# A change to a kernel

A Trainium2 kernel in Tile. Each change is traced through the code before it is run; then its result is given, and at the end why.

## The inputs

From the reference program:

~~~python
D_MODEL = 1024
BATCH = 1
SEQ = 512
DEPTH = 2
GRID_W = 64
CTX_LEN = 256
ATTN_HEADS = 4
ATTN_HEAD_DIM = 64
ATTN_V_DIM = 2 * ATTN_HEAD_DIM
ATTN_WIDTH = ATTN_HEADS * ATTN_V_DIM
QK_WIDTH = ATTN_HEADS * 2 * ATTN_HEAD_DIM
POOL_WINDOWS = (2, 4, 8, 16)
POOL_WIDTH = D_MODEL // 4
POOL_GROUP = POOL_WIDTH // len(POOL_WINDOWS)
CONV_WIDTH = D_MODEL // 4
CONV_KERNEL = 31
CONV_PAD = CONV_KERNEL // 2
MIX_WIDTH = ATTN_WIDTH + POOL_WIDTH + CONV_WIDTH
IN_WIDTH = 2 * QK_WIDTH + ATTN_WIDTH + POOL_WIDTH + 2 * CONV_WIDTH
SPLITS = (QK_WIDTH, 2 * QK_WIDTH, 2 * QK_WIDTH + ATTN_WIDTH,
          2 * QK_WIDTH + ATTN_WIDTH + POOL_WIDTH,
          2 * QK_WIDTH + ATTN_WIDTH + POOL_WIDTH + CONV_WIDTH)
FFN_HIDDEN = ((8 * D_MODEL + 3 * 256 - 1) // (3 * 256)) * 256
ROPE_THETA = 10000.0
EPS = 1e-6
BLOCK_Q = 128
DEPTH_2 = 1
V_HEAD_DIM = 128
QK_NOPE_DIM = 128
QK_ROPE_DIM = 64
Q_LORA_RANK = 256
KV_LORA_RANK = 256
MLA_HEADS = D_MODEL // (2 * V_HEAD_DIM)
def setup_inputs(seed=0):
    out = dict(first_inputs(seed))
    for name, value in second_inputs(seed + 1).items():
        if name != "x":
            out[name + "_2"] = value
    return out
def setup_inputs(seed=0):
    import zlib
    import numpy as np
    out = dict(_drawn_inputs(seed))
    spreads = {}
    factors = {'b_mod': 3.061,
     'norm1_g': 8.0,
     'q_norm_g': 8.0,
     'k_norm_g': 8.0,
     'lambda_q1': 6.71,
     'lambda_k1': 8.0,
     'lambda_q2': 27.064,
     'lambda_k2': 2.846,
     'subln_g': 46.277,
     'pool_scale': 8.0,
     'conv_dw_b': 64.0,
     'conv_ln_g': 64.0,
     'conv_ln_b': 64.0,
     'norm2_g': 6.446,
     'ctx_2': 6.376,
     'c_ctx_2': 2.701,
     'b_mod_2': 2.929,
     'g_norm_mix_2': 4.187,
     'g_norm_ffn_2': 16.298,
     'g_q_norm_2': 24.841,
     'w_uq_2': 3.503,
     'g_kv_norm_2': 24.499,
     'lb_fwd_2': 8.0,
     'lb_bwd_2': 8.0,
     'g_hgrn_norm_2': 44.445}
    for name, (base, spread) in spreads.items():
        noise = np.random.default_rng([zlib.crc32(name.encode()), seed]).standard_normal(out[name].shape)
        drawn = base * np.exp(spread * noise) if base else spread * noise
        out[name] = __import__('jax').numpy.asarray(drawn.astype(out[name].dtype))
    for name, factor in factors.items():
        out[name] = (out[name] * factor).astype(out[name].dtype)
    return out
~~~

## The kernel

This version passes the check below. Parts that the changes do not touch are left out, as marked.

~~~python
import math
from contextlib import ExitStack
import numpy as np
import concourse.bass as bass
import concourse.tile as tile
from concourse import mybir
from concourse._compat import with_exitstack
F32 = mybir.dt.float32
F32R = mybir.dt.float32r
I32 = mybir.dt.int32
AF = mybir.ActivationFunctionType
ALU = mybir.AluOpType
# ... lines 13 to 15 left out
NX = 512
NCX = 256
NT = NX + NCX
KD = D // 128
FF = 2816
NJ = FF // 128
# ... lines 22 to 57 left out
def _shape_constants():
# ... lines 59 to 70 left out
    same = (pp[:, None] // 64) == (pp[None, :] // 64)
# ... lines 72 to 76 left out
    L = 256
# ... lines 78 to 92 left out
def layout(inp):
# ... lines 94 to 160 left out
    for l in range(3):
        o[f"w_out{l}"] = np.stack([_ktile(wo[l][:, s * 256:(s + 1) * 256]) for s in range(4)])
        g, u = up[l]
        o[f"w_up{l}"] = np.stack([
            _ktile(np.concatenate([g[:, j * 128:j * 128 + 128], u[:, j * 128:j * 128 + 128]], 1)) for j in range(NJ)])
        parts = []
        for j0, jn, cn in DOWN[l]:
            for s in range(D // cn):
                parts.append(_ktile(dn[l][j0 * 128:(j0 + jn) * 128, s * cn:(s + 1) * cn]))
# ... lines 170 to 176 left out
class Weights:
# ... lines 178 to 180 left out
    def _load(self, spec):
# ... lines 182 to 185 left out
        if kind == "mod":
            raws = []
            for s in halves:
                raw = k.p_raw.tile([128, hn], F32, tag="raw", name="raw")
                nc.sync.dma_start(out=raw, in_=ap[:, s])
                raws.append(raw)
# ... lines 192 to 195 left out
        for s in halves:
            raw = k.p_raw.tile([128, hn], F32, tag="raw", name="raw")
            nc.sync.dma_start(out=raw, in_=ap[:, s])
            for q in (slice(0, hn // 2), slice(hn // 2, hn)):
                h = hi[:, s][:, q]
                nc.scalar.copy(out=h, in_=raw[:, q])
                nc.gpsimd.tensor_tensor(out=lo[:, s][:, q], in0=raw[:, q], in1=h.bitcast(F32), op=ALU.subtract)
        return hi, lo
    def next(self, key):
        while self.done < min(len(self.specs), self.used + 1 + self.ahead):
            self.q.append(self._load(self.specs[self.done][1:]))
            self.done += 1
        assert self.specs[self.used][0] == key, (self.specs[self.used][0], key)
        self.used += 1
        return self.q.pop(0)
class K:
# ... lines 212 to 220 stand in the diff
        mm(ps, lhsT=lh, rhs=rl, start=False, stop=False)
        return mm(ps, lhsT=ll, rhs=rh, start=False, stop=stop)
    def order(self, ins, after):
        self.tc.add_manual_dep(
            ins.ins, after.ins.name,
            mybir.DependencyInfo(mybir.DependencyClass.NoSync, mybir.DependencyReason.DATA), reason="bank")
    def pv(self, name, i=None, n=1):
        o, w = PV_OFF[name]
        if i is None:
            return self.PV[:, o:o + w]
        return self.PV[:, o + i:o + i + n]
    def ps(self, shape, tag="pj"):
        return self.p_ps.tile(shape, F32, tag=tag, name=tag, bufs=2)
    def any_ps(self, shape, tags=("pj", "ap")):
        self.bank = (getattr(self, "bank", 0) + 1) % len(tags)
        return self.ps(shape, tags[self.bank])
    def s2(self, shape, name="s2t"):
        return self.p_ps.tile(shape, F32, tag="s2", name=name, bufs=2)
    def tmp(self, tag, shape):
        return self.p_tmp.tile(shape, F32, tag=tag, name=tag, bufs={"nm": 2, "sq": 2, "ev": 2}.get(tag, 1))
    def small(self, shape, name="smallt"):
        return self.p_small.tile(shape, F32, tag="small", name=name)
# ... lines 243 to 253 left out
    def colsum(self, ps, chunks):
        nc = self.nc
        last = None
        for t in range(ps.shape[1]):
            for i, c in enumerate(chunks):
                j = nc.tensor.matmul(ps[:, t, :], lhsT=c[:, t * 128:t * 128 + 128], rhs=self.ones, start=i == 0, stop=i == len(chunks) - 1)
                if last is not None and i == 0:
                    self.order(j, last)
                last = j
    def rstd_rows(self, chunks, n, scale, r=None, tag="ap"):
        nt = n // 128
        ps = self.ps([128, nt, 128], tag)
        self.colsum(ps, chunks)
        y = self.rsqrt(ps[:, :, 0], scale, nt)
        if r is None:
            r = self.ps([128, n], tag)
        for t in range(nt):
            self.nc.tensor.transpose(r[:, t * 128:t * 128 + 128], y[:, t:t + 1].to_broadcast([128, 128]), self.ident)
        return r
    def split(self, hi, lo, src, lo_eng=None):
        self.nc.scalar.copy(out=hi, in_=src)
# ... lines 275 to 278 left out
    def mod_slot(self, l, s, tag="pj"):
        nc = self.nc
        if (l, s) == (2, 0):
            self.cond("c_2", "c_ctx_2")
        raw = [r.rearrange("p (k n) -> p k n", k=4) for r in self.WM.next(("mod", l, s))]
        ps = self.ps([128, 256], tag)
        for k in range(KD):
            g = 32 * (k % 4)
            nc.tensor.matmul(ps[g:g + 32], lhsT=self.cond_t[:, k, :], rhs=raw[k // 4][:, k % 4, :],
                             start=k < 4, stop=k >= 4, tile_position=(0, g))
        ev = self.tmp("ev", [128, 256])
        def post():
            nc.scalar.copy(out=ev, in_=ps)
        def post2():
            pt = self.ps([128, 2, 128], tag)
            for i in range(2):
                nc.tensor.transpose(pt[:, i, :], ev[:, i * 128:i * 128 + 128], self.ident)
            m = self.MOD[l][:, 2 * s:2 * s + 2, :]
            nc.vector.tensor_reduce(out=m, in_=pt.rearrange("p c (j r) -> p c r j", j=4)[:, :, 0:2, :], axis=AX.X, op=ALU.add)
            bc = lambda ap: ap.unsqueeze(2).to_broadcast([128, 2, 2])
            nc.vector.tensor_tensor(out=m, in0=m, in1=bc(self.pv(f"b_mod{l}", 2 * s, 2)), op=ALU.add)
            q = s // 4
# ... lines 301 to 307 stand in the diff
        n = NX if seg == "x" else NCX
        p = self.p_hx if seg == "x" else self.p_hc
        return [(p.tile([128, n], F32R, tag="h" + seg + "h", name="hh"), p.tile([128, n], F32R, tag="h" + seg + "l", name="hl"))
                for _ in range(KD)]
    def sumsq(self, chunks, n):
        nc = self.nc
        acc = self.tmp("rt", [128, n])
        for i, x in enumerate(chunks):
            sq = self.tmp("sq", [128, n]) if i else acc
            nc.scalar.activation(out=sq, in_=x, func=AF.Square)
            if i:
                nc.vector.tensor_tensor(out=acc, in0=sq, in1=acc, op=ALU.add)
        return acc
    def row_rms(self, x, last):
        nc = self.nc
        sq = []
        for k in range(KD):
            sq.append(self.p_u.tile([128, 256], F32, tag="s", name="s", bufs=8))
            nc.scalar.activation(out=sq[k], in_=x[:, k, :], func=AF.Square)
            if 0 < k < KD - 2 and not last:
                nc.gpsimd.tensor_tensor(out=sq[0], in0=sq[0], in1=sq[k], op=ALU.add)
        return self.rstd_rows(sq if last else [sq[0]] + sq[KD - 2:], 256, 1.0 / D)
# ... lines 330 to 348 left out
    def first_norm(self, xc, xt):
# ... lines 350 to 353 left out
        for x, _, _, _, rc in segs:
            sq = []
# ... lines 356 to 376 left out
    def proj_tm(self, w, ps, h, tok, co, n, kn=KD):
# ... lines 378 to 385 left out
    def proj_tm_group(self, w, ps, hx, hc, g, co=0, n=256, kn=KD):
        self.proj_tm(w, ps, hc if g == 0 else hx, 0 if g == 0 else (g - 1) * 256, co, n, kn)
    def wv(self, key, kn=KD):
# ... lines 389 to 391 left out
        if self.dbg is not None and name in self.dbg:
# ... lines 393 to 445 left out
    def pool_dst(self, l):
        for u in self.up:
            self.nc.gpsimd.memset(u, 0.0)
        def dst(ct, c, n, p):
            o = c + 8 if (l == 0 and c < NCX) else (c + 24 if l == 0 else c - NCX + 8)
            self.nc.scalar.copy(out=self.up[ct][:, o:o + n], in_=p)
        return dst
    def cc(self, c):
        return c if self.CW == NX + NCX + PAD and c < NCX else (c + PAD if self.CW != NX else c - NCX)
    def pool_mix(self, pa, l, ct):
# ... lines 456 to 458 left out
        for L in ([NCX] if l == 0 else []) + [NX]:
            segs.append((L, self.up[ct][:, o:o + L + 16], self.up[ct][:, o + 8:o + 8 + L]))
            o += L + 16
        def means():
            for L, u, v in segs:
                s = [None] * 4
                prev, ln = u, L + 16
                for i in range(2 if ct == 0 else 4):
# ... lines 467 to 469 left out
                    ln -= st
                    add(t[r, 0:ln], prev[r, 0:ln], prev[r, st:st + ln])
# ... lines 472 to 486 left out
        def weights():
            pw = self.tmp("ev", [128, 128])
            nc.sync.dma_start(out=pw, in_=self.I["poolw"][l][:, 128 * ct:128 * ct + 128])
            for L, _, v in segs:
# ... lines 491 to 497 stand in the diff
        m, u = mix[6 + ct][:, 0:W], self.uc[ct]
        acc = mix[3][:, 0:W]
# ... lines 500 to 513 left out
    def conv_ln(self, pa, l, mix, c, L):
# ... lines 515 to 517 left out
        tmp = [self.uc[ct][:, c0:c0 + L] for ct in range(2)]
        def mean():
# ... lines 520 to 525 left out
        def norm():
            r = self.rstd_rows(tmp, L, 1.0 / 256, tag="pj")
            for ct in range(2):
                s = tmp[ct]
                nc.vector.scalar_tensor_tensor(out=m[ct], in0=m[ct], scalar=self.pv(f"lng{l}", ct), in1=r, op0=ALU.mult, op1=ALU.mult)
# ... lines 531 to 537 stand in the diff
        def post():
            for j in range(2):
                self.nc.scalar.copy(out=vs[j][:, 2 * g:2 * g + 2, :], in_=ps[:, :, j * 128:j * 128 + 128])
        return post
    def qk_item(self, w, g, hx, hc, post):
# ... lines 543 to 550 stand in the diff
        fm = lambda n: [(n, ct, g) for ct in "01" for g in gr]
        tm = lambda n: [(n, g) for g in "012"]
        taps = [("t", ct, j) for ct in "01" for j in range(0, TAPS, 4)]
        mod = lambda n: [("m",)] * n
        def merge(*ls):
            out = list(ls[0])
            for extra in ls[1:]:
                n, k, r = len(out), 0, []
                for i, it in enumerate(out):
                    r.append(it)
                    while k < len(extra) * (i + 1) // n:
                        r.append(extra[k])
# ... lines 563 to 566 left out
        nm = self.MODS_MIX[l]
        return [
            [it for n in "gu" for it in fm(n) if it[2] != "2"] + [it for n in "gu" for it in fm(n) if it[2] == "2"] + q0 + v0,
            merge(tm("q1") + fm("p"), taps[:7], mod(nm[0])),
            merge(tm("v1") + tm("q2"), taps[7:], mod(nm[1])),
            merge(tm("q3") + [("pool", 0), ("pool", 1)] + [("ln", g) for g in ((0, 1) if l == 0 else (1,))], mod(nm[2])),
            merge([("sp", int(g), k) for g in gr for k in (0, 1)], mod(nm[3])),
# ... lines 574 to 591 stand in the diff
            for t in range(2):
                nc.gpsimd.tensor_tensor(out=y4[:, t], in0=q4[:, t], in1=g4.unsqueeze(2).to_broadcast([128, 2, 2, 64]), op=ALU.mult)
        else:
            tt = slice(2 * g - 2, 2 * g)
            t2 = self.tmp("sq", [128, 8, 64])
            f = lambda x: x.rearrange("p (a c) d -> p a c d", c=2)
            cgt = cg[:, tt].rearrange("p t a d -> p (t a) d").unsqueeze(2)
            sgt = sg[:, tt].rearrange("p t a d -> p (t a) d").unsqueeze(2)
            nc.gpsimd.tensor_tensor(out=f(y), in0=f(qn), in1=cgt.to_broadcast([128, 4, 2, 64]), op=ALU.mult)
            for e in range(2):
                nc.vector.tensor_tensor(
                    out=f(t2)[:, :, :, e::2], in0=f(qn)[:, :, :, 1 - e::2],
                    in1=sgt[:, :, :, e::2].to_broadcast([128, 4, 2, 32]), op=ALU.mult)
            nc.gpsimd.tensor_tensor(out=y, in0=y, in1=t2, op=ALU.add)
    def qk_turn(self, l, g, y, qk):
        nc = self.nc
        y4 = y.rearrange("p (t a c) d -> p t a c d", t=2, a=2)
        a0 = 1 if (l == 1 and g == 0) else 0
        pt = self.ps([128, 2, 256])
        for a in range(a0, 2):
            for t in range(2):
                nc.tensor.transpose(pt[:, a, t * 128:t * 128 + 128], y4[:, t, a].rearrange("p c d -> p (c d)"), self.ident)
        cs = slice(g * 256, g * 256 + 256)
        self.split(qk[:, a0:2, 0, cs], qk[:, a0:2, 1, cs], pt[:, a0:2])
    def softmax_exp(self, pa, s, nk, ss, tag, scale=1.0):
# ... lines 617 to 621 left out
        e = pa.tile([128, NT], F32, tag=tag, name="e", bufs=2)
        nc.scalar.activation(out=e[:, 0:nk], in_=s[:, 0:nk], func=AF.Exp, bias=nm, scale=scale, accum_out=ss)
        return e
    def pv_product(self, pa, e, nk, v, o, after):
# ... lines 626 to 629 left out
        for j0 in range(0, nj, step):
# ... lines 631 to 633 left out
            at = pa.tile([128, 3, 128], F32, tag="at", name="at", bufs=2)
            nc.scalar.copy(out=at[:, 0:step], in_=pt)
# ... lines 636 to 673 left out
        on = pa.tile([128, 2, 128], F32, tag="on", name="on", bufs=2)
# ... lines 675 to 681 left out
        for hd in range(4):
# ... lines 683 to 709 left out
    def ffn(self, l, pf, hx, hc, xt, xc, then, at=None):
# ... lines 711 to 775 left out
    def pool(self, name, bufs=1, side=None):
        return self.tc.tile_pool(name=name, bufs=bufs, side=side, reuse_waits="tile")
    def layer(self, l):
# ... lines 779 to 782 left out
        with self.pool(f"a{l}") as pa:
            self.uc = [pa.tile([128, self.CW + 2 * PAD], F32, tag="uc", name="uc", bufs=2) for ct in range(2)]
            tables = self.qk_tables(pa, l)
            with self.pool(f"mix{l}") as pmix:
# ... lines 787 to 797 left out
                v, qk, ws = [], [], {}
# ... lines 799 to 812 left out
                def issue(it):
                    name = it[0]
                    if name in self.SLOT and name not in ws:
                        ws[name] = self.wv(("in", l, self.SLOT[name]))
                        if name[0] == "v":
                            v.extend(pa.tile([128, 6, 128], F32, tag="v", name="v", bufs=3) for _ in range(2))
                        if name[0] == "q":
                            qk.append(pa.tile([128, 2, 2, NT], F32R, tag="qk", name="qk", bufs=2))
                    w = ws.get(name)
                    if name in dsts:
                        return self.fm_item(w, int(it[1]), seg[it[2]], dsts[name])
                    if name[0] == "v":
                        return self.v_item(w, int(it[1]), hx, hc, v[-2:])
                    if name[0] == "q":
                        return self.qk_item(w, int(it[1]), hx, hc, lambda g, ps, t=qk[-1]: self.qk_post(pa, l, g, ps, t, tables))
                    if name == "m":
                        return self.mod_slot(*self.mods.pop(0))
                    if name == "t":
                        def taps():
                            with self.tc.high_priority(-1500):
                                self.conv_taps(pa, l, mix, int(it[1]), it[2], min(it[2] + 4, TAPS))
                        return taps
                    if name == "pool":
# ... lines 836 to 845 stand in the diff
                cur, k = -1, 0
                for hd in self.attn(pa, l, qk, v, mix, lambda g: splits(g, (3,))):
                    if hd != cur:
                        run(win[cur + 1][k:] if cur >= 0 else ())
                        self.flush_items((f"q{hd}", f"v{hd // 2}"))
                        if hd == 3:
                            hm, hmc = self.new_h("x"), (self.new_h("c") if full else None)
                        cur, k, t = hd, 0, 0
                    t += 1
# ... lines 855 to 874 stand in the diff
        nc = self.nc
        sh = self.tmp("sq", [128, NX])
# ... lines 877 to 888 left out
    def lower_bounds(self, pb):
        nc = self.nc
        self.LB, self.OML = [], []
        for n in ("lbf", "lbb"):
            t = self.pv(n)
            a, b = t[:, 0:4], t[:, 4:8]
            mx = pb.tile([128, 4], F32, name="lbm" + n)
            e = pb.tile([128, 2, 4], F32, name="lbe" + n)
            lb = pb.tile([128, 4], F32, name="lb" + n)
            om = pb.tile([128, 4], F32, name="om" + n)
            nc.vector.tensor_tensor(out=mx, in0=a, in1=b, op=ALU.max)
            nc.vector.tensor_tensor(out=e[:, 0], in0=a, in1=mx, op=ALU.subtract)
            nc.vector.tensor_tensor(out=e[:, 1], in0=b, in1=mx, op=ALU.subtract)
            nc.scalar.activation(out=e, in_=e, func=AF.Exp)
            nc.vector.tensor_tensor(out=mx, in0=e[:, 0], in1=e[:, 1], op=ALU.add)
            nc.vector.reciprocal(out=mx, in_=mx)
            nc.vector.tensor_tensor(out=lb, in0=e[:, 0], in1=mx, op=ALU.mult)
            nc.vector.tensor_scalar(out=om, in0=lb, scalar1=-0.5, scalar2=0.5, op0=ALU.mult, op1=ALU.add)
            nc.vector.tensor_tensor(out=lb, in0=lb, in1=om, op=ALU.add)
            self.LB.append(lb)
            self.OML.append(om)
    def hgrn_items(self, pool, i, hx, hc, into):
        nc = self.nc
        both = [(CTX, NCX, hc), (LAT, NX, hx)]
        into["sig"], into["hq"] = [[], []], []
        ws = {}
        def weights(n):
# ... lines 916 to 918 left out
        def gate(d, j, k):
            if k == 0:
                into["sig"][d].append(pool.tile([128, NT], F32, tag="sig", name="sig", bufs=4))
            s, (c, n, h) = into["sig"][d][j], both[k]
            ps = self.ps([128, n])
            self.proj_fm(weights(d), j * 128, [(ps, h)])
            return lambda: nc.scalar.activation(out=s[:, c], in_=ps, func=AF.Tanh, scale=0.5)
        def value(g):
# ... lines 927 to 929 left out
            self.proj_tm_group(weights(2), ps, hx, hc, g)
            return lambda: nc.scalar.copy(out=into["v"][:, 2 * g:2 * g + 2, :], in_=ps)
        def query(j):
            q = pool.tile([128, NX], F32, tag="hq", name="hq", bufs=2)
            into["hq"].append(q)
            ps = self.ps([128, NX])
            self.proj_fm(weights(3), j * 128, [(ps, hx)])
            return lambda: nc.scalar.copy(out=q, in_=ps)
        return [[lambda d=d, j=j, k=k: gate(d, j, k) for j in range(2) for k in range(2)] for d in range(2)] + [
            [lambda g=g: value(g) for g in range(3)], [lambda j=j: query(j) for j in range(2)]]
    def hgrn_head(self, pg, hd, inp, out):
        nc = self.nc
        j = hd % 2
        cs = slice(j * 128, j * 128 + 128)
        sig, v, hq = inp["sig"], inp["v"], inp["hq"][j]
        states, qis = [], []
        for d in range(2):
            f = sig[d][j]
            nc.vector.tensor_scalar(out=f, in0=f, scalar1=self.OML[d][:, hd:hd + 1], scalar2=self.LB[d][:, hd:hd + 1], op0=ALU.mult, op1=ALU.add)
            kk = pg.tile([128, NT], F32, tag="g3", name="kk", bufs=3)
            nc.vector.tensor_scalar(out=kk, in0=f, scalar1=-1.0, scalar2=1.0, op0=ALU.mult, op1=ALU.add)
            nc.scalar.activation(out=f, in_=f, func=AF.Ln)
            b = pg.tile([128, NT], F32, tag="g3", name="b", bufs=3)
            if d == 0:
                nc.vector.tensor_tensor_scan(b, self.rst[:, 0:NT], f, 0.0, ALU.mult, ALU.add)
            else:
                nc.vector.tensor_tensor_scan(b[:, ::-1], self.rst[:, NT:0:-1], f[:, ::-1], 0.0, ALU.mult, ALU.add)
            b3 = b.rearrange("p (c t) -> p c t", t=64)
            ref = (31, 32)[d]
            end = (63, 0)[d]
            dec = pg.tile([128, 12, 1], F32, tag="dec", name="dec", bufs=2)
            nc.scalar.activation(out=dec, in_=b3[:, :, end:end + 1], func=AF.Exp)
            x3 = b3[:, 4:12]
            early, late = (slice(0, 32), slice(32, 64))[::1 if d == 0 else -1]
            c3 = lambda t: t.rearrange("p (c t) -> p c t", t=64)
            qe = pg.tile([128, NX], F32, tag="g2", name="qe", bufs=2)
            ek = pg.tile([128, NX], F32, tag="g2", name="ek", bufs=2)
            nc.vector.tensor_tensor(out=c3(qe), in0=x3, in1=x3[:, :, ref:ref + 1].to_broadcast([128, 8, 64]), op=ALU.subtract)
            nc.scalar.activation(out=ek, in_=qe, func=AF.Exp, scale=-1.0)
            nc.scalar.activation(out=qe, in_=qe, func=AF.Exp)
            for t, hs in ((self.KH[d], early), (self.KH[1 - d], late)):
                nc.gpsimd.tensor_tensor(out=c3(t)[:, :, hs], in0=c3(ek)[:, :, hs], in1=c3(kk)[:, 4:12, hs], op=ALU.mult)
            nc.vector.tensor_tensor(out=qe, in0=qe, in1=hq, op=ALU.mult)
            nc.scalar.copy(out=c3(self.QL[d])[:, :, late], in_=c3(qe)[:, :, late])
            qi = pg.tile([128, NX], F32, tag="qi", name="qi", bufs=2)
            nc.scalar.activation(out=qi, in_=b[:, LAT], func=AF.Exp)
            nc.gpsimd.tensor_tensor(out=qi, in0=qi, in1=hq, op=ALU.mult)
            qis.append(qi)
            nc.vector.tensor_tensor(out=f.rearrange("p (c t) -> p c t", t=64), in0=b3[:, :, end:end + 1].to_broadcast([128, 12, 64]), in1=b3, op=ALU.subtract)
            nc.scalar.activation(out=f, in_=f, func=AF.Exp)
            nc.vector.tensor_tensor(out=f, in0=f, in1=kk, op=ALU.mult)
            klt = pg.tile([128, 6, 128], F32, tag="g3", name="klt", bufs=3)
            for j0, jn in ((0, 4), (4, 2)):
                pt = self.ps([128, 4, 128], "ap")
                for jj in range(jn):
                    nc.tensor.transpose(pt[:, jj], f[:, (j0 + jj) * 128:(j0 + jj) * 128 + 128], self.ident)
                nc.scalar.copy(out=klt[:, j0:j0 + jn], in_=pt[:, 0:jn])
            pa = self.ps([128, 4, 128], "ap")
            for t in range(4):
                ts = slice(t * 128, t * 128 + 128)
                i0 = nc.tensor.matmul(pa[:, t], lhsT=self.KH[d][:, ts], rhs=qe[:, ts], start=True, stop=False)
                if t:
                    self.order(i0, last)
                last = nc.tensor.matmul(pa[:, t], lhsT=self.KH[1 - d][:, ts], rhs=self.QL[d][:, ts], start=False, stop=True)
            nc.vector.copy_predicated(self.AT[d].rearrange("p (a b) -> p a b", a=4), self.tri[:, d].unsqueeze(1).to_broadcast([128, 4, 128]), pa)
            order = list(range(12)) if d == 0 else [3, 2, 1, 0] + list(range(11, 3, -1))
            st = pg.tile([128, 8, 128], F32, tag="st", name="st", bufs=2)
            cur = None
            for g in range(2):
                pp = self.s2([128, 2, 4, 128])
                chunks = [c for c in order[6 * g:6 * g + 6] if c != order[-1]]
                for i, c in enumerate(chunks):
                    r = slice(64 * (c % 2), 64 * (c % 2) + 64)
                    nc.tensor.matmul(pp[:, c % 2, i // 2], lhsT=klt[r, c // 2], rhs=v[r, c // 2, cs], start=True, stop=True)
                for i, c in enumerate(chunks):
                    n = 6 * g + i + 1
                    p = pp[:, c % 2, i // 2]
                    dst = st[:, order[n] - 4] if n >= 4 else pg.tile([128, 128], F32, tag="stc", name="stc", bufs=2)
                    if cur is None:
                        nc.vector.tensor_copy(out=dst, in_=p)
                    else:
                        nc.vector.scalar_tensor_tensor(out=dst, in0=cur, scalar=dec[:, c], in1=p, op0=ALU.mult, op1=ALU.add)
                    cur = dst
            states.append(st)
        asum = pg.tile([128, 4, 128], F32, tag="g2", name="asum", bufs=2)
        nc.vector.tensor_tensor(out=asum.rearrange("p a b -> p (a b)"), in0=self.AT[0], in1=self.AT[1], op=ALU.add)
        po = self.ps([128, 4, 128], "ap")
        last = None
        for t in range(4):
            i0 = nc.tensor.matmul(po[:, t], lhsT=asum[:, t], rhs=v[:, t + 2, cs], start=True, stop=False)
            if last is not None:
                self.order(i0, last)
            for d in range(2):
                for hf in range(2):
                    c = 2 * t + hf
                    last = nc.tensor.matmul(po[64 * hf:64 * hf + 64, t], lhsT=qis[d][:, c * 64:c * 64 + 64], rhs=states[d][:, c],
                                            start=False, stop=d == 1, tile_position=(0, 64 * hf))
        sq = pg.tile([128, 4, 128], F32, tag="g2", name="hsq", bufs=2)
        nc.scalar.activation(out=sq, in_=po, func=AF.Square)
        ss = self.p_small.tile([128, 4], F32, tag="ss", name="ss", bufs=4)
        nc.vector.tensor_reduce(out=ss, in_=sq, axis=AX.X, op=ALU.add)
        r = self.rsqrt(ss, 1.0 / 128, 4)
        nc.vector.tensor_tensor(out=sq, in0=po, in1=r.unsqueeze(2).to_broadcast([128, 4, 128]), op=ALU.mult)
        pt = self.ps([128, 4, 128], "ap")
        for t in range(4):
            nc.tensor.transpose(pt[:, t], sq[:, t], self.ident)
        nc.vector.scalar_tensor_tensor(out=out, in0=pt.rearrange("p a b -> p (a b)"), scalar=self.GHH, in1=out, op0=ALU.mult, op1=ALU.mult)
    def block2_mix(self, pmix):
# ... lines 1038 to 1040 left out
        nc.gpsimd.tensor_scalar(out=self.GHH, in0=self.pv("ghn"), scalar1=0.5, scalar2=None, op0=ALU.mult)
        oml = [pmix.tile([128, NX], F32, name=f"oml{i}") for i in range(4)]
        ins = [{}, {}]
        items = self.hgrn_items(pmix, 0, hx, hc, ins[0])
        with self.pool("mla") as pm:
            self.mla(pm, oml, items)
        with self.pool("hgrn") as pg:
            self.tri = pg.tile([128, 2, 128], I32, name="tri")
            nc.sync.dma_start(out=self.tri.rearrange("p a b -> p (a b)"), in_=self.I["k_tri"])
            self.rst = pg.tile([128, NT + 1], F32, name="rst")
            nc.gpsimd.memset(self.rst, 1.0)
            nc.gpsimd.memset(self.rst[:, 0:NT + 1:64], 0.0)
            self.AT = [pg.tile([128, 512], F32, name=f"at{d}") for d in range(2)]
            self.KH = [pg.tile([128, NX], F32, name=f"kh{d}") for d in range(2)]
            self.QL = [pg.tile([128, NX], F32, name=f"ql{d}") for d in range(2)]
            for t in self.AT + self.KH + self.QL:
                nc.gpsimd.memset(t, 0.0)
            self.lower_bounds(pg)
            om = [pg.tile([128, NX], F32, name=f"om{i}") for i in range(4)]
            def gates(i):
                w = self.wv(("in2", 10 + i))
                for j in range(2):
                    self.push(self.out_gate(w, j, hx, om[2 * i + j]))
                self.flush_items()
            gates(0)
            with self.tc.high_priority(300):
                for hd in range(2):
                    self.hgrn_head(pg, hd, ins[0], om[hd])
            for it in sum(self.hgrn_items(pmix, 1, hx, hc, ins[1]), []):
                self.push(it())
            gates(1)
            hm = self.new_h("x")
            for hd in range(4):
                self.split(hm[hd][0], hm[hd][1], oml[hd])
            for hd in range(2):
                self.split(hm[4 + hd][0], hm[4 + hd][1], om[hd])
            for hd in range(2, 4):
                self.hgrn_head(pg, hd, ins[1], om[hd])
                self.split(hm[4 + hd][0], hm[4 + hd][1], om[hd])
        return hm
    def out_gate(self, w, j, hx, om):
        nc = self.nc
        ps = self.ps([128, NX])
        self.proj_fm(w, j * 128, [(ps, hx)])
        def post():
            nc.scalar.activation(out=om, in_=ps, func=AF.Tanh, scale=0.5)
            nc.vector.scalar_tensor_tensor(out=om, in0=om, scalar=1.0, in1=ps, op0=ALU.add, op1=ALU.mult)
        return post
    def mla(self, pm, out, fill):
        nc = self.nc
        hx, hc = self.hx, self.hc
        both = [(CTX, NCX, hc), (LAT, NX, hx)]
        tabs = pm.tile([128, 2, NX], F32, name="rope2")
# ... lines 1094 to 1096 left out
        kvn = [pair(NT, f"kvn{j}") for j in range(2)]
        qnn = [pair(NX, f"qnn{j}") for j in range(2)]
        kr = pair(NT, "kr")
        with self.pool("lat", side="right") as pl:
            ckv = [pl.tile([128, NT], F32, name=f"ckv{j}") for j in range(2)]
            kp = pl.tile([128, NT], F32, name="kp")
            cq = [pl.tile([128, NX], F32, name=f"cq{j}") for j in range(2)]
            def proj(w, co, t, c, n, h):
                ps = self.ps([128, n])
                self.proj_fm(w, co, [(ps, h)])
                self.push(lambda: nc.scalar.copy(out=t[:, c], in_=ps))
# ... lines 1108 to 1115 left out
            for j in range(2):
                proj(w, j * 128, cq[j], slice(0, NX), NX, hx)
            self.flush_items()
            with self.tc.high_priority(300):
                self.lora_norm(ckv, [(c, n) for c, n, _ in both], "gkv", kvn)
                self.lora_norm(cq, [(slice(0, NX), NX)], "gq", qnn)
                self.rope2(kp[:, LAT], kp[:, LAT], tabs)
                self.split(kr[0], kr[1], kp)
        for it in fill[0]:
            self.push(it())
# ... lines 1126 to 1128 left out
        with self.pool("mla2", side="right") as pr:
            vs, kns, qns, qrs, ws = {}, {}, {}, {}, {}
            def item_v(hd, g):
# ... lines 1132 to 1135 left out
                def post():
# ... lines 1137 to 1139 left out
            def item_k(hd, i):
                if i == 0:
                    kns[hd] = pair(NT, f"kn{hd}", "kn")
# ... lines 1143 to 1146 left out
            def item_q(hd):
                qns[hd] = pair(NX, f"qn{hd}", "qn")
                ps = self.ps([128, NX])
                self.proj_fm(ws[hd // 2][1], (hd % 2) * 128, [(ps, qnn)], kn=2)
                return lambda: self.split(qns[hd][0], qns[hd][1], ps)
            def item_r(hd):
                qr = qrs[hd] = pr.tile([128, NX], F32R, tag="qr", name="qr", bufs=2)
                ps = self.ps([128, NX])
                self.proj_fm(ws[hd // 2][1], 256 + (hd % 2) * 128, [(ps, qnn)], kn=2)
                def post():
                    q = self.tmp("nm", [128, NX])
                    nc.scalar.copy(out=q, in_=ps)
                    self.rope2(q, q, tabs)
                    nc.scalar.copy(out=qr, in_=q)
                    nc.vector.tensor_tensor(out=qr[64:128], in0=q[64:128], in1=qr[64:128].bitcast(F32), op=ALU.subtract)
                return post
            def head(hd):
# ... lines 1164 to 1166 left out
                for it in ([lambda g=g: item_v(hd, g) for g in range(3)] if hd % 2 == 0 else []) + [
                        lambda: item_r(hd), lambda: item_q(hd), lambda: item_k(hd, 0), lambda: item_k(hd, 1)]:
                    self.push(it(), f"mla{hd}")
            head(0)
            prev, k, n = None, 0, 0
            for hd in range(4):
                self.flush_items((f"mla{hd}",))
                for g in range(2):
                    for i in range(2):
                        if i == 0:
                            og = {n: self.p_small.tile([128, 2], F32, tag="g" + n, name=n, bufs=3) for n in ("r0", "ss")}
                        with self.tc.high_priority(300):
                            e = self.mla_scores(pm, g, i, kns[hd], qns[hd], qrs[hd], kr, og)
                            if prev is not None:
# ... lines 1181 to 1184 left out
                        k += 1
                        m = min(len(fill), len(fill) * k // 14)
# ... lines 1187 to 1192 stand in the diff
        nc = self.nc
        t = slice((2 * g + i) * 128, (2 * g + i) * 128 + 128)
        s = self.s2([128, 1024])
        for ks in (slice(0, 512), slice(512, NT)):
            self.mm3(s[:, ks], qn[0][:, t], qn[1][:, t], kn[0][:, ks], kn[1][:, ks], True, False)
            nc.tensor.matmul(s[:, ks], lhsT=qr[:, t], rhs=kr[0][:, ks], start=False, stop=False)
            nc.tensor.matmul(s[:, ks], lhsT=qr[:, t], rhs=kr[1][:, ks], start=False, stop=True)
        return self.softmax_exp(pm, s, NT, og["ss"][:, i:i + 1], "e0", 1.0 / math.sqrt(192.0))
    def mla_values(self, pm, hd, g, i, e, v, og, out):
# ... lines 1202 to 1205 left out
        og["last"] = self.pv_product(pm, e, NT, v, o[:, i], og["last"])
# ... lines 1207 to 1209 left out
        on = self.tmp("ev", [128, 2, 128])
        nc.vector.tensor_tensor(out=on, in0=o, in1=r.unsqueeze(2).to_broadcast([128, 2, 128]), op=ALU.mult)
# ... lines 1212 to 1214 left out
        nc.scalar.copy(out=out[hd][:, g * 256:g * 256 + 256], in_=pt)
    def load_x(self, pool, name, src, n, bufs=None):
# ... lines 1217 to 1220 left out
        nc, tc, I = self.nc, self.tc, self.I
        es = self.ctx
        con = es.enter_context(tc.tile_pool(name="con", bufs=1))
        self.p_raw = es.enter_context(tc.tile_pool(name="raw", bufs=4))
        self.p_w = es.enter_context(tc.tile_pool(name="w", bufs=2))
        self.p_tmp = es.enter_context(tc.tile_pool(name="tmp", bufs=2))
        self.p_small = es.enter_context(tc.tile_pool(name="small", bufs=4))
        self.p_hx = es.enter_context(tc.tile_pool(name="hx", bufs=KD))
        self.p_ps = es.enter_context(tc.tile_pool(name="ps", bufs=1, space=PSUM))
# ... lines 1230 to 1243 left out
        self.mods = [(l, s) for l in range(3) for s in (0, 4, 1, 5, 2, 6, 3, 7) + tuple(range(8, 24))]
# ... lines 1245 to 1317 left out
        I = self.I
        specs = []
        def std(key, ap, n=2048):
# ... lines 1321 to 1368 left out
def kernel(**inputs):
# ... lines 1370 to 1373 left out
    ins = {}
    for k in INPUTS:
        a = arrays[f"in_{k}"]
        ins[k] = nc.dram_tensor(f"in_{k}", a.shape, mybir.dt.from_np(a.dtype), kind="ExternalInput").ap()
# ... lines 1378 to 1383 left out
~~~

## The check

Each version is built for the chip and then run in the instruction-level simulator with its race detector on. The run must end, and the outputs must be finite and agree with the reference within bounds. A version can fail by a data race, a semaphore race, a deadlock, NaN or inf, wrong values, a read of memory that it has not written, or a refusal by the build. The simulator fills memory that was never written with NaN and refuses most reads of bytes that still belong to an earlier tile. Tile gives a tile its slot at its first write; tiles of one tag take their slots in the order in which the code first writes them, while other ready work may be reordered; a deadlock over slots is found when the kernel is built. The race detector takes semaphore waits and drains, with what follows from them, as order. Queue order serves between TensorE's matmuls and transposes, except in the row-tile case below; on another engine it does not order a compute instruction's write after an earlier compute instruction's read, whatever the distance. It also counts as data races, when nothing orders them, two engines on one PSUM bank and 32-partition quadrant, reads included; two matmuls from different row tiles of one tiling mode into one bank and quadrant; and two Pool instructions in which different Q7 cores both read or both write the same 16 partitions, the cores being counted from each operand's start partition. A wait on an engine's compute instruction covers its earlier compute instructions. Most reads of SBUF or PSUM bytes last written under another tensor's name are refused, padding included.

## Change 1, to the kernel above

~~~diff
--- before.py
+++ after.py
@@ -212,9 +212,10 @@
     def __init__(self, tc, ins, out, ctx, dbg=None, stop=None):
         self.tc, self.nc, self.I, self.out, self.ctx = tc, tc.nc, ins, out, ctx
         self.dbg, self.stop = dbg, stop
-        self.pending = []
+        self.pending, self.clock = [], 0.0
     def mm3(self, ps, lh, ll, rh, rl, start, stop, after=None):
         mm = self.nc.tensor.matmul
+        self.clock += 3 * max(rh.shape[-1], 256) / 2400
         i = mm(ps, lhsT=lh, rhs=rh, start=start, stop=False)
         if after is not None:
             self.order(i, after)
@@ -301,7 +302,7 @@
             if q in (1, 4):
                 g = bc(self.pv(f"n{1 if q == 1 else 2}g{l}", 2 * (s % 4), 2))
                 nc.vector.scalar_tensor_tensor(out=m, in0=m, scalar=1.0, in1=g, op0=ALU.add, op1=ALU.mult)
-        return post, post2
+        return [(0, post), (2, post2)]
     def modcol(self, l, q, k, ci):
         return self.MOD[l][:, 8 * q + k, ci:ci + 1]
     def new_h(self, seg):
@@ -491,7 +492,7 @@
                 ps = self.ps([128, L])
                 nc.tensor.matmul(ps, lhsT=pw, rhs=v, start=True, stop=True)
                 nc.scalar.activation(out=v, in_=ps, func=AF.Identity, scale=self.pv(f"pscale{l}", ct))
-        return means, weights
+        return [(0, means), (14, weights)]
     def conv_taps(self, pa, l, mix, ct, j0, j1):
         nc = self.nc
         W = self.CW
@@ -531,7 +532,7 @@
                 nc.scalar.activation(out=s, in_=m[ct], func=AF.Tanh, scale=0.5, bias=self.LNBH[:, ct:ct + 1])
                 nc.vector.tensor_scalar(out=s, in0=s, scalar1=0.5, scalar2=0.5, op0=ALU.mult, op1=ALU.add)
                 nc.vector.scalar_tensor_tensor(out=m[ct], in0=m[ct], scalar=self.pv(f"lnb{l}", ct), in1=s, op0=ALU.add, op1=ALU.mult)
-        return mean, norm
+        return [(0, mean), (5, norm)]
     def v_item(self, w, g, hx, hc, vs):
         ps = self.ps([128, 2, 256])
         self.proj_tm_group(w, ps, hx, hc, g)
@@ -543,8 +544,8 @@
         ps = self.ps([128, 2, 256])
         self.proj_tm_group(w, ps, hx, hc, g)
         return post(g, ps)
-    MODS_MIX = [(0, 8, 10, 2), (4, 8, 10, 4)]
-    MODS_FFN = [[1] * 6 + [0] * (NJ - 6), [1] * 12 + [0] * (NJ - 12), [0] * NJ]
+    MODS_MIX = [(0, 6, 10, 8), (2, 6, 8, 8)]
+    MODS_FFN = [[0] * NJ, [1] * 16 + [0] * 6, [0] * NJ]
     SLOT = {"g": 0, "u": 1, "p": 2, "v0": 3, "q0": 4, "q1": 5, "v1": 6, "q2": 7, "q3": 8}
     def windows(self, l):
         gr = ("0", "1", "2") if l == 0 else ("1", "2")
@@ -574,18 +575,19 @@
         ]
     def qk_post(self, pa, l, g, ps, qk, tables):
         y = pa.tile([128, 8, 64], F32, tag="y", name="y", bufs=2)
-        return lambda: self.qk_norm(l, g, ps, y, tables), lambda: self.qk_turn(l, g, y, qk)
+        return [(0, lambda: self.qk_norm(l, g, ps, y, tables)), (10, lambda: self.qk_turn(l, g, y, qk))]
     def qk_norm(self, l, g, ps, y, tables):
         nc = self.nc
         g4, cg, sg = tables
         p8 = ps.rearrange("p t (g d) -> p (t g) d", d=64)
         sq = self.tmp("sq", [128, 8, 64])
+        nc.scalar.copy(out=y, in_=p8)
         nc.scalar.activation(out=sq, in_=p8, func=AF.Square)
         ss = self.p_small.tile([128, 8], F32, tag="ss", name="ss", bufs=4)
         nc.vector.tensor_reduce(out=ss, in_=sq, axis=AX.X, op=ALU.add)
         r = self.rsqrt(ss, 1.0 / 64, 8)
         qn = self.tmp("nm", [128, 8, 64])
-        nc.vector.tensor_tensor(out=qn, in0=p8, in1=r.unsqueeze(2).to_broadcast([128, 8, 64]), op=ALU.mult)
+        nc.vector.tensor_tensor(out=qn, in0=y, in1=r.unsqueeze(2).to_broadcast([128, 8, 64]), op=ALU.mult)
         q4 = qn.rearrange("p (t a c) d -> p t a c d", t=2, a=2)
         y4 = y.rearrange("p (t a c) d -> p t a c d", t=2, a=2)
         if g == 0:
@@ -836,10 +838,11 @@
                         return self.pool_mix(pa, l, it[1])
                     if name == "ln":
                         return self.conv_ln(pa, l, mix, (0, NCX)[it[1]], (NCX, NX)[it[1]])
+                    self.flush_items(("pool", "ln"))
                     return lambda: splits(it[1], ((4, 5, 6, 7), (0, 1, 2))[it[2]])
                 def run(items):
                     for it in items:
-                        self.push(issue(it), it[0])
+                        self.push(issue(it), it[0], {"m": 1.0}.get(it[0], 0.0))
                 win = self.windows(l)
                 nt = 6 if full else 4
                 run(win[0])
@@ -855,20 +858,31 @@
                     n = len(win[hd + 1]) * t // nt
                     run(win[hd + 1][k:n])
                     k = n
+                    self.tick(4.0)
                 self.flush_items()
         return hm, hmc
-    def push(self, posts, name=None):
-        for q in self.pending:
-            q[0].pop(0)()
-        self.pending = [q for q in self.pending if q[0]]
-        if posts is not None:
-            self.pending.append(([posts] if callable(posts) else list(posts), name))
+    def push(self, stages, name=None, cost=0.0):
+        if callable(stages):
+            stages = [(0, stages)]
+        self.pending.append([self.clock + cost + stages[0][0], list(stages), name])
+        self.tick(cost)
+    def tick(self, cost=0.0):
+        self.clock += cost
+        while self.pending and min(q[0] for q in self.pending) <= self.clock:
+            self.stage()
+    def stage(self):
+        q = min(self.pending, key=lambda q: q[0])
+        q[1].pop(0)[1]()
+        if q[1]:
+            q[0] = max(self.clock, q[0]) + q[1][0][0]
+        else:
+            self.pending.remove(q)
     def flush_items(self, names=None):
-        while self.pending and (names is None or any(q[1] in names for q in self.pending)):
-            self.push(None)
+        while any(names is None or q[2] in names for q in self.pending):
+            self.stage()
     def mod_fill(self, n, tag="pj", flush=True):
         for _ in range(n):
-            self.push(self.mod_slot(*self.mods.pop(0), tag))
+            self.push(self.mod_slot(*self.mods.pop(0), tag), None, 1.0)
         if flush:
             self.flush_items()
     def rope2(self, y, src, tabs):
@@ -1187,6 +1201,7 @@
                         for it in fill[n:m]:
                             self.push(it())
                         n = m
+                        self.tick(3.5)
             self.mla_values(*prev)
             self.flush_items()
     def mla_scores(self, pm, g, i, kn, qn, qr, kr, og):
~~~

### Trace

1. The hunks in order.
- `__init__`, `mm3`: a Python `clock`, advanced by each `mm3`; no instruction.
- `mod_slot`, `pool_mix`, `conv_ln`, `qk_post`: second stages get delays 2, 14, 5, 10; tags "ev", "pj", "y", `self.up`, `self.uc`, `mix`.
- `MODS_MIX`, `MODS_FFN`: `self.mods` pops move; `MOD`, tag "raw".
- `qk_norm`: new ScalarE copy PSUM to `y`; the multiply reads `y`.
- `issue`: flush of "pool" and "ln" before an "sp" item; "m" costs 1.0; `tick(4.0)` per attention trip.
- `push`, `tick`, `stage`, `flush_items`, `mod_fill`: stages fire by clock, stage 0 at once.
- `mla`: `tick(3.5)` per trip.

2. The clock. One `mm3` with 256 columns or fewer adds 3·256/2400 = 0.32; with 512 columns, 0.64. A token group of two tiles with `kn=KD` = 8 adds 16·0.32 = 5.12 if `proj_tm` makes one `mm3` per tile and k; its body is left out. `push` evaluates `issue(it)` first, so a delay-0 stage is due at `clock + cost` and runs in the same `tick`. Before, it ran at the next push. Each evacuation follows its own matmuls in code, since `ps` is written inside the item call.

3. Does the modulation count still total 72? `self.mods` holds 3·24 = 72. Old: layer 0 mix 0+8+10+2 = 20, FFN 6; layer 1 mix 26, FFN 12; sum 64, which leaves 8 for the start. New: 24 + 0 + 24 + 16 = 64. The total is unchanged.

4. Is each `MOD` slot written before its first read? The order per layer is slots 0,4,1,5,2,6,3,7, then 8 to 23.
- After the layer 0 mix: 8+24 = 32 pops against 28 before, so `MOD[0]` is complete and `MOD[1]` slots 0 to 7 exist, closed by `self.flush_items()` at the end of `layer`.
- FFN 0 pops none: 32 at its end, against 34. Layer 1's first norm needs q = 0, 1, slots 0 to 7, which are pops 24 to 31. Exactly met.
- Layer 1 mix: 32 to 56, so `MOD[1]` is complete at 48 and `MOD[2]` slots 0 to 7 at 56.
- FFN 1: 16 pops to 72.
Every boundary holds what its printed indices require.

5. Tag "y", `bufs=2`. The tile is made in `qk_post`, first written by the new copy at stage 0, last read by the transposes in `qk_turn` at +10. Can three be live with the oldest reader stuck behind a waiting instruction?
- Let group 0 be pushed at T. Its turn is due at T+10. Group 1 is pushed at T+5.12.
- Group 2's matmuls bring the clock to T+10.24. In `tick`, `min` picks due time T+10 before T+10.24, so turn 0 is written before norm 2. Two tiles are live.
- In window 0 the lines building `q0` and `v0` are left out; any item between only adds clock.
- Were the increment smaller, the third copy would wait for a slot freed by TensorE transposes that depend on `y` of group 0 and a "pj" slot, tested next.

6. Tag "pj", `bufs=2`. `qk_turn` takes `pt` after `issue` has written group 2's `ps`. Live: `ps` of group 2 (unread until norm 2) and `pt`. Group 1's `ps` is released by norm 1, already written in code. `pt` gets that slot; `split` reads it; norm 2's copy needs the `y` slot freed by turn 0's transposes. The chain norm 1, transposes 0, copy 2 has no cycle. The multiply no longer reads PSUM, so `ps` is released earlier than before.

7. The new copy itself. ScalarE reads fp32 PSUM and writes fp32 SBUF, both [128, 8, 64]; legal. Its neighbour, the Square, is on the same engine, so VectorE leaves that bank altogether, which removes a pairing the Trainium skill page "PSUM — Partial Sum Buffer" names as a collision. `y` is then read by VectorE into `qn` and overwritten by `nc.gpsimd.tensor_tensor(out=f(y), in0=f(qn), ...)`. That write needs `qn`, so it waits on the instruction that read `y`. All of `y` is now written under its own name; the values equal `p8`.

8. Tag "ev", `bufs=2`. `mod_slot`: `ev` written at `post`, read at `post2`, due +2. Back-to-back "m" items cost 1.0: item A posts at 1, due again at 3; B posts at 2; C is pushed with due time 3. The tie goes to A, first in `pending`, so `post2` of A precedes `post` of C. In floating point, A's time is (c+1)+2 and C's ((c+1)+1)+1; a rounding split could swap them. In that case `post` C waits on A's transposes, which need a "pj" slot: B's `ps` is released by `post` B, so one is free. No cycle. `pw` in `weights` is written and read inside one stage.

9. Do late stages precede their readers?
- `qk_turn` writes `qk`; `self.flush_items((f"q{hd}", f"v{hd // 2}"))` runs stages until none with those names remain, before head `hd` is traced.
- `weights` (+14) writes `self.up`, `norm` (+5) writes `mix[6+ct]`; the "sp" items with indices (4,5,6,7) read them. The new `self.flush_items(("pool", "ln"))` sits in `issue` ahead of the returned lambda and matches `it[0]`. Closed.
- `splits(g, (3,))` reads `mix[3]`, which is not a pool or conv output.
- With "ln" 0 and "ln" 1 interleaved, `c0:c0 + L` ranges differ per segment.

10. Do stages now run too early? The "sp" lambda runs at once and needs `hm`, made at `hd == 3`. At that change `run(win[3][k:])` comes first, then `new_h`; window 4 items run only with `hd` = 3. Delayed-0 taps follow the gate evacuations, which also run at once. "ln" `mean` in window 3 follows all taps of windows 1 and 2. `means` follows the "p" items of window 1. `mix[3]` as `acc` is finished with by window 2, before head 3 writes it.

11. `mla` and block 2. Every pushed value there is a callable at delay 0, so `pending` is empty after each push and `tick(3.5)` does nothing unless a `mod_slot` stage remains. The old `push(None)` idiom would now fail on `stages[0]`; the only printed use was in `flush_items`, which is rewritten. Calls in `ffn` are left out. Every printed `issue` branch returns a callable or a list of pairs.

12. Tag "raw", `bufs=4`, and "w". The spec list asserted in `next` is built in left-out lines; `windows` and the two constants are class-level. A "mod" load takes two raw tiles, freed by that slot's matmuls. Windows already held 10 "m" items; the new maximum is also 10. No tile grows, so no space sum is needed.

13. Weighing. No printed line shows an unordered access, an early read or a slot cycle. The riskiest new access is the copy into `y` with two slots and a turn delayed by 10; it is closed by `min(self.pending, key=lambda q: q[0])` placing the older turn first, and by the flush before each head. The next risk, late `weights` and `norm`, is closed by `flush_items(("pool", "ln"))`. What remains is a slot deadlock at build from left-out tag users, which is possible but not shown. The forecast is a pass.

Verdict before the run: it passes the check (chance of passing: 66 in 100).

### Result

The version deadlocked.

~~~text
DeadlockException: Deadlock detected!
Tile ev_3989 (needed by I-3990, InstDMACopy from kernel.py::490) is waiting for a slot of tag 'ev' (without tag= or offset=, a tile's tag is its name) of pool 'tmp' (bufs=2); all of that tag's slots are held by ev_3972, ev_3987.
Tile raw_4225 (needed by I-4226, InstDMACopy from kernel.py::190) is waiting for a slot of tag 'raw' (without tag= or offset=, a tile's tag is its name) of pool 'raw' (bufs=4); all of that tag's slots are held by raw_3974, raw_3976, raw_4133, raw_4135.
If the tiles on a line above must be live at the same time, raise bufs= for their tag or give some of them another tag.
  line 1394, in kernel: with tile.TileContext(nc, schedule_with_timeline_sim=True) as tc:
~~~

## Trying a fix

The message: `ev_3989`, the `pw` DMA of `weights`, waits while `ev_3972` and `ev_3987`, likely two modulation tiles, hold both "ev" slots. At clock c, `mod_slot` A runs `post` at c+1 and owes `post2` at c+3; B runs `post` at c+2. A `weights` stage due before c+3 is written next. Its `ps` precedes A's `pt` in tag "pj", but its matmul needs `pw`, `pw` needs A's "ev" slot, and A's transposes need `pt`: a cycle. Later modulation matmuls queue behind it, so `raw_4225` likely waits as a consequence. The change's delay in `return [(0, post), (2, post2)]` exceeds the item cost 1.0. A repair must keep at most one modulation tile live across stages. Delay 1 does so without new space, and also covers C's `post` in step 8.

~~~diff
--- before.py
+++ after.py
@@ -303,5 +303,5 @@
                 g = bc(self.pv(f"n{1 if q == 1 else 2}g{l}", 2 * (s % 4), 2))
                 nc.vector.scalar_tensor_tensor(out=m, in0=m, scalar=1.0, in1=g, op0=ALU.add, op1=ALU.mult)
-        return [(0, post), (2, post2)]
+        return [(0, post), (1, post2)]
     def modcol(self, l, q, k, ci):
         return self.MOD[l][:, 8 * q + k, ci:ci + 1]
~~~

A's `post2` is now due no later than B's `post`; equal times come from the same addition of 1.0, and `min` takes the older entry. One modulation "ev" tile plus `pw` then fit two slots. No tile grows. The risk left is a second slot cycle in "y" or "pj" behind the 10, 14 and 5 delays, or two `mean` stages before the first `norm` in left-out code. A pass is more likely than not. Chance of passing: 74 in 100.

The patched version passed the check.

The run confirms that the kernel builds and passes with delay 1; the patched version was not run on a chip. The patch cures the cycle in the code order, adds no space and keeps the clocked stages. It gives up one clock unit of delay for every modulation item. Giving `pw` a tag of its own in `weights` would be another place to mend; no run tested that. So the try's sentence that a repair "must keep at most one modulation tile live across stages" is too strict: it names one way to break the cycle.

## Why change 1 failed

The deciding rule is the check's: tiles of one tag are first written in code order. So the transposes that would free an "ev" slot cannot take their "pj" tile ahead of the one that `weights` writes.

In the original kernel, `push` advanced every pending item by one stage, oldest first. The older item's `post2` therefore preceded the next item's `post`, and no more than one modulation `ev` was open when `weights` ran.

On a chip. The build stops while the instructions are being ordered, so no program exists and nothing reaches a chip.

The trace in hindsight. Step 8 went wrong. It had two `ev` tiles open between B's `post` and A's `post2`, tested only a third "m" item as the next claimant, and dismissed the other with "`pw` in `weights` is written and read inside one stage." That bounds how long `pw` holds a slot, not whether it can get one. The step never applied the first-write order to "pj" for that stage.

The printed code showed the risk. Window 3 merges `mod(nm[2])`, 10 items in layer 0, into 7 others, the pool items among them. `len(extra) * (i + 1) // n` gives 1, 2, 4, 5, 7, 8, 10, so two "m" items stand side by side after the third, fifth and seventh of them.

Step 13 looked for the remaining risk in "left-out tag users", although the stages that closed the cycle are printed. The counts of steps 3 and 4 hold.

To carry over. When a change defers a tile's last reader so that every slot of its tag can be held, list each other stage that allocates that tag and can be traced in the gap. Check whether the deferred reader then has to wait for such a stage, for instance because the stage, once it has its slot, first-writes a tile of a second tag that the deferred reader also needs.
